# A change to a kernel

A Trainium2 kernel in raw Bass. Each change is traced through the code before it is run; then its result is given, and at the end why.

## The inputs

From the reference program:

~~~python
D_MODEL = 1024
BATCH = 1
SEQ = 256
DEPTH = 1
CHUNK = 64
Q_BLOCK = 128
DA_HEADS = 8
DA_HEAD_DIM = 64
SB_HEADS = 16
SB_HEAD_DIM = 64
DA_QK = DA_HEADS * DA_HEAD_DIM
DA_V = DA_HEADS * 2 * DA_HEAD_DIM
SB_W = SB_HEADS * SB_HEAD_DIM
IN_SIZES = (DA_QK, DA_QK, DA_QK, DA_QK, DA_V, SB_W, SB_W, SB_W, D_MODEL, D_MODEL)
IN_COLS = sum(IN_SIZES)
N_EXPERTS = 32
TOP_K = 4
D_EXPERT = D_MODEL
SWIGLU_LIMIT = 7.0
SWIGLU_ALPHA = 1.702
EXPERT_BLOCK = 256
EPS = 1e-6
kernel_name = "hybrid_diffattn_stickbreak_moe_adaln"
_drawn_inputs = setup_inputs
def setup_inputs(seed: int = 0) -> dict:
    key = jax.random.key(seed)
    ks = jax.random.split(key, 24)
    f32 = jnp.float32
    D, E, F = D_MODEL, N_EXPERTS, D_EXPERT
    nrm = lambda k, shape, s: jax.random.normal(k, shape, f32) * s
    return {
        "x": nrm(ks[0], (BATCH, SEQ, D), 1.0),
        "c": nrm(ks[1], (BATCH, D), 1.0),
        "w_ada": nrm(ks[2], (DEPTH, D, 6 * D), 0.5 * D ** -0.5),
        "b_ada": nrm(ks[3], (DEPTH, 6 * D), 0.02),
        "norm1_g": 1.0 + nrm(ks[4], (DEPTH, D), 0.02),
        "w_in": nrm(ks[5], (DEPTH, D, IN_COLS), D ** -0.5),
        "lam_q1": nrm(ks[6], (DEPTH, DA_HEAD_DIM), 0.1),
        "lam_k1": nrm(ks[7], (DEPTH, DA_HEAD_DIM), 0.1),
        "lam_q2": nrm(ks[8], (DEPTH, DA_HEAD_DIM), 0.1),
        "lam_k2": nrm(ks[9], (DEPTH, DA_HEAD_DIM), 0.1),
        "subln_g": 1.0 + nrm(ks[10], (DEPTH, 2 * DA_HEAD_DIM), 0.02),
        "w_pa": nrm(ks[11], (DEPTH, DA_V, D), DA_V ** -0.5),
        "w_pb": nrm(ks[12], (DEPTH, SB_W, D), SB_W ** -0.5),
        "w_o": nrm(ks[13], (DEPTH, D, D), D ** -0.5),
        "norm2_g": 1.0 + nrm(ks[14], (DEPTH, D), 0.02),
        "router_w": nrm(ks[15], (DEPTH, D, E), D ** -0.5),
        "router_b": nrm(ks[16], (DEPTH, E), 0.01),
        "w_gu": nrm(ks[17], (DEPTH, E, D, 2 * F), D ** -0.5),
        "b_gu": nrm(ks[18], (DEPTH, E, 2 * F), 0.02),
        "w_down": nrm(ks[19], (DEPTH, E, F, D), F ** -0.5),
        "b_down": nrm(ks[20], (DEPTH, E, D), 0.02),
        "final_g": 1.0 + nrm(ks[21], (D,), 0.02),
    }
def setup_inputs(seed=0):
    import zlib
    import numpy as np
    out = dict(_drawn_inputs(seed))
    spreads = {}
    factors = {'norm1_g': 3.512,
     'lam_q1': 4.032,
     'lam_k2': 8.0,
     'subln_g': 10.862,
     'b_gu': 8.0,
     'b_down': 34.804,
     'final_g': 20.578,
     'norm2_g': 3.26,
     'router_b': 4.493}
    for name, (base, spread) in spreads.items():
        noise = np.random.default_rng([zlib.crc32(name.encode()), seed]).standard_normal(out[name].shape)
        drawn = base * np.exp(spread * noise) if base else spread * noise
        out[name] = __import__('jax').numpy.asarray(drawn.astype(out[name].dtype))
    for name, factor in factors.items():
        out[name] = (out[name] * factor).astype(out[name].dtype)
    return out
~~~

## The kernel

This version passes the check below. Parts that the changes do not touch are left out, as marked.

~~~python
import math
from contextlib import ExitStack
import concourse.bass as bass
import numpy as np
from concourse import mybir
F32 = mybir.dt.float32
I32 = mybir.dt.int32
ALU = mybir.AluOpType
ACT = mybir.ActivationFunctionType
AX = mybir.AxisListType
P = 128
D = 1024
T = 256
KT = D // P
TT = T // P
DH = 64
DAH, SBH = 8, 16
CHUNKMASK = 64
NE, TOPK = 32, 4
# ... lines 20 to 25 left out
ADA_COLS = 2048
# ... lines 27 to 33 left out
CAP = 64
FCAP = 32
FURTHER_BLOCKS = (T - CAP) // FCAP
# ... lines 37 to 40 left out
class Order:
    def __init__(self, engine, sem):
        self.engine, self.sem, self.base, self.steps = engine, sem, 0, 0
    def then(self, instruction):
        instruction.then_inc(self.sem, 1)
        self.steps += 1
        self.engine.wait_ge(self.sem, self.base + self.steps)
    def start_at(self, base):
        self.base, self.steps = base, 0
def build(nc, x, c, w_ada, b_ada, norm1_g, w_in, lam_q1, lam_k1, lam_q2, lam_k2, subln_g, w_pa, w_pb, w_o,
          norm2_g, router_w, router_b, w_gu, b_gu, w_down, b_down, final_g, out):
    ctx = ExitStack()
    with ctx:
        def sb(name, shape, dt=F32):
            return ctx.enter_context(nc.sbuf_tensor(name, shape, dt))
# ... lines 56 to 71 left out
        xres = sb("xres", [P, TT, D])
        xn = sb("xn", [P, TT, D])
        scratch = sb("scratch", [P, 5120])
        at = [0]
        def part(n):
# ... lines 77 to 79 left out
        da_s = part(4 * 384).rearrange("p (b m n) -> p b m n", b=2, m=2)
        sb_t = part(2 * 384).rearrange("p (b n) -> p b n", b=2)
# ... lines 82 to 84 left out
        sb_l = part(3 * 384).rearrange("p (b n) -> p b n", b=3)
        sb_a = part(3 * 384).rearrange("p (b n) -> p b n", b=3)
        dist = part(384)
# ... lines 88 to 92 left out
        xT = part(512).rearrange("p (j a s) -> p j a s", j=4, a=2)
        g_sb = part(512).rearrange("p (j a s) -> p j a s", j=4, a=2)
        sig = part(512).rearrange("p (j a s) -> p j a s", j=4, a=2)
        u_sb = part(512).rearrange("p (j a s) -> p j a s", j=4, a=2)
        act_sb = part(512).rearrange("p (j a s) -> p j a s", j=4, a=2)
        x_raw, g_raw, u_raw, y_sb, g2b = part(512), part(512), part(512), part(512), part(512)
        lg, r_a, r_b = (scratch[:, 3072 + 64 * n:3136 + 64 * n].rearrange("p (t e) -> p t e", t=TT)
# ... lines 100 to 111 stand in the diff
        neg_ones, neg_tri = back[:, 0:P], back[:, P:2 * P]
        vec = sb("vec", [P, R_END])
        bgu = sb("bgu", [P, NE, 16])
        mod = sb("mod", [P, 48])
        a1 = sb("a1", [P, KT])
        a2 = sb("a2", [P, KT])
        lam = sb("lam", [P, 4])
        nsub = sb("nsub", [P, 1])
        stat = sb("stat", [P, 8])
        smax = sb("smax", [P, 2, 4])
        ssum = sb("ssum", [P, 2, 4])
        srec = sb("srec", [P, 2, 4])
        osq = sb("osq", [P, 16])
        rw_sb = sb("rw_sb", [P, KT, NE])
        rb_sb = sb("rb_sb", [1, NE])
        shift = sb("shift", [P, NE])
        top8 = sb("top8", [P, TT, 8])
        r1 = sb("r1", [P, TT, NE + 1])
        sel = sb("sel", [P, TT, NE])
        gates = sb("gates", [P, TT, NE])
        over = sb("over", [NE, FURTHER_BLOCKS + 1])
        passes_f = sb("passes_f", [1, 2, NE])
        passes = sb("passes", [1, 2, NE], I32)
        small = sb("small", [P, 8])
        first_of = ident[:, 0:P:32]
        vt = xn[0:R_END, 0, 0:P]
        vt_pairs = xn[0:12, 1, 0:2 * P]
        fgb = xn[:, 0, :]
        bgu_rows = gu_ring[:, 11, 0:512]
        bank = [ctx.enter_context(nc.psum_tensor(f"bank{n}", [P, 512], F32)) for n in range(8)]
        slot_in = [sem(f"slot_in{n}") for n in range(16)]
# ... lines 143 to 217 left out
        passes_ready = sem("passes_ready")
# ... lines 219 to 223 left out
        xraw_ready = sem("xraw_ready")
        takenT_done = sem("takenT_done")
        xTe_ready = sem("xTe_ready")
# ... lines 227 to 232 left out
        act_ready = sem("act_ready")
        back_done = sem("back_done")
        back_ready = sem("back_ready")
# ... lines 236 to 238 left out
        f_onehot = sem("f_onehot")
        f_gated = sem("f_gated")
        f_taken = sem("f_taken")
        f_xraw = sem("f_xraw")
        f_takenT = sem("f_takenT")
        f_xT_ready = sem("f_xT_ready")
        f_gu_done = sem("f_gu_done")
# ... lines 246 to 251 left out
        f_act = sem("f_act")
# ... lines 253 to 255 left out
        f_added = sem("f_added")
        f_own = sem("f_own")
        f_mark = sem("f_mark")
# ... lines 259 to 266 left out
        def wait_group(eng, group, h):
            chunk = 2 * group + h
            eng.wait_ge(slot_in[group_slots(group)[h]], (chunk // 8 + 1) * 16)
        USES = [7] * 4 + [8] * 4 + [0] * 8
# ... lines 271 to 283 stand in the diff
            return 28 + 2 * n
        def turn_pa(half):
# ... lines 286 to 292 left out
        def _(sp):
            def load_gu(expert, half, j):
                first = 8 * half + 2 * j
                sp.dma_start(gu_ring[:, first:first + 2, :].rearrange("p r n -> p (r n)"),
                             w_gu[0, bass.ds(expert, 1), j * 2 * P:(j + 1) * 2 * P, :]
                             .rearrange("a (p r) n -> p (a r n)", r=2)).then_inc(slot_in[first], 16)
            def load_down(expert, a):
                sp.dma_start(down_ring[:, 2 * a:2 * a + 2, :].rearrange("p s n -> p (s n)"),
                             w_down[0, bass.ds(expert, 1), a * 4 * P:(a + 1) * 4 * P, :]
                             .rearrange("a (p r) n -> p (a r n)", r=4)).then_inc(down_in[a], 16)
            def load_group_chunk(n, h):
                w, g = GROUPS[n]
                slot = group_slots(n)[h]
                sp.dma_start(group_chunk(n, h), weights[w][0, h * 512:(h + 1) * 512, g * CW:(g + 1) * CW]
                             .rearrange("(k p) n -> p k n", p=P)).then_inc(slot_in[slot], 16)
            weights = {"in": w_in, "pa": w_pa, "pb": w_pb, "o": w_o}
            for a in range(2):
                for kt in range(KT):
                    if (a, kt) == (0, 2):
                        for rows_, src in ((slice(R_C, R_N1), c[0, :].rearrange("(r f) -> r f", f=P)),
# ... lines 313 to 316 left out
                            sp.dma_start(xn[rows_, 0, 0:P], src).then_inc(small_in, 16)
                    sp.dma_start(ada_chunk(kt, a), w_ada[0, kt * P:(kt + 1) * P, 0:ADA_COLS]
# ... lines 319 to 321 left out
            for n, (w, g) in enumerate(GROUPS):
                if n < 2:
                    continue
                if n == len(GROUPS) - 1:
                    sp.wait_ge(sbpv_done, SBH)
                    for half in range(2):
                        sp.dma_start(y_sb[64 * half:64 * half + NE, :], b_down[0, :, half * 512:(half + 1) * 512]
# ... lines 329 to 332 left out
                if n >= 4:
                    former = GROUPS[n - 4]
                    if former[0] == "ada":
                        sp.wait_ge(ada_read, 2 * (former[1] - 4) + 2)
                    else:
                        sp.wait_ge(filled, 2 * FILL[former] + 2)
                if n == 4:
                    sp.dma_start(bgu_rows, b_gu[0, :, :].rearrange("e (x f) -> (e x) f", f=4 * P)).then_inc(bgu_in, 16)
                    sp.dma_start(rw_sb[:].rearrange("p (j r) e -> p j (r e)", r=2),
                                 router_w[0, :, :].rearrange("(j p r) e -> p j (r e)", p=P, r=2)).then_inc(router_in, 16)
                    sp.dma_start(rb_sb[:], router_b[0:1, :]).then_inc(router_in, 16)
                for h in range(2):
                    slot = group_slots(n)[h]
                    if w == "ada":
                        kt, cols = 2 * (g % 4) + h, slice(g // 4 * ADA_COLS, (g // 4 + 1) * ADA_COLS)
                        sp.dma_start(gu_ring[:, slot, :], w_ada[0, kt * P:(kt + 1) * P, cols]).then_inc(slot_in[slot], 16)
                    else:
                        load_group_chunk(n, h)
            for j in range(4):
                if j == 2:
                    sp.wait_ge(merged_ready, 4)
                    for pair in (2, 3):
                        load_gu(1, 1, pair)
                if j < 3:
                    sp.wait_ge(filled, 2 * (len(FILL) - 3 + j))
                else:
                    sp.wait_ge(mixed_done, 4)
                load_gu(0, 0, j)
            sp.wait_ge(x1_ready, 4)
# ... lines 362 to 374 stand in the diff
                load_item_gu(n * 2 + 1, 1)
                load_item_down(n * 2)
# ... lines 377 to 381 left out
            with sp.Fori(TOGETHER // 2 + 1, PAIRS) as n:
# ... lines 383 to 385 left out
            sp.wait_ge(taken_done, NE + 1)
            sp.dma_start(fgb, final_g.partition_broadcast(P)).then_inc(fg_in, 16)
            for tt in range(TT):
                sp.wait_ge(out_ready, tt + 1)
                sp.dma_start(out[0, tt * P:(tt + 1) * P, :], xres[:, tt, :]).then_inc(out_done, 16)
            sp.wait_ge(out_done, 16 * TT)
        @block.gpsimd
        def _(pool):
            own = Order(pool, pool_own)
            def tri(m, fill, keep_when, base, step, channel):
                return nc.gpsimd.affine_select(out=m, in_=m, compare_op=keep_when, fill=fill, base=base,
                                               pattern=[[step, P]], channel_multiplier=channel)
            nc.gpsimd.memset(ones[:], 1.0).then_inc(consts, 1)
            own.then(nc.gpsimd.memset(ident[:], 0.0))
            tri(ident[:], 1.0, ALU.not_equal, 0, -1, 1).then_inc(consts, 1)
            nc.gpsimd.iota(dist[:, 0:128], pattern=[[-1, 128]], base=0, channel_multiplier=1,
                           allow_small_or_imprecise_dtypes=True).then_inc(consts, 1)
            nc.gpsimd.iota(dist[:, 128:384], pattern=[[-1, 256]], base=P, channel_multiplier=1,
# ... lines 404 to 410 stand in the diff
            tri(neg_tri, 0.0, ALU.is_ge, 0, -1, 1).then_inc(consts, 1)
            own.then(nc.gpsimd.memset(before[:], 1.0))
            tri(before[:], 0.0, ALU.is_gt, 0, 1, -1).then_inc(consts, 1)
            def causal(m):
                v = m.rearrange("p (a n) -> p a n", a=3)[:, 0:3:2, :]
                return nc.gpsimd.affine_select(out=v, in_=v, compare_op=ALU.is_gt, fill=0.0, base=0,
                                               pattern=[[0, 2], [1, P]], channel_multiplier=-1)
# ... lines 418 to 425 left out
        def _(act):
            own = Order(act, act_own)
            A = nc.scalar.activation
            for row, a, b in ((R_LQ, lam_q1, lam_q2), (R_LK, lam_k1, lam_k2)):
                act.dma_start(xn[row:row + 1, 0, 0:DH], a[0:1, :]).then_inc(small_in, 16)
                act.dma_start(xn[row:row + 1, 0, DH:P], b[0:1, :]).then_inc(small_in, 16)
# ... lines 432 to 434 left out
            act.dma_start(xres[:, :, :], x[0, :, :].rearrange("(t p) n -> p t n", p=P)).then_inc(x_in, 16)
            nc.scalar.preload_act_table(ACT.Sqrt)
            act.wait_ge(x_in, 16)
            for tt in range(TT):
                A(hT[:, 4 * tt:4 * tt + 4, :], xres[:, tt, :].rearrange("p (k t) -> p k t", k=4), ACT.Square,
                  accum_out=stat[:, tt:tt + 1]).then_inc(sq_done, 1)
            act.wait_ge(ms_ready, 1)
            A(stat[:, 4:6], stat[:, 2:4], ACT.Sqrt).then_inc(root_ready, 1)
            act.wait_ge(lam_done, 1)
            for n in range(2):
                A(lam[:, n:n + 1], bank[(7, 4)[n]][:, 256:257], ACT.Exp).then_inc(lam_exp, 1)
            def copy_rows(part_):
                act.wait_ge(ada_summed, part_)
                A(rows[part_], bank[5][:, :], ACT.Copy).then_inc(rows_ready, 1)
            act.wait_ge(ada_first, 1)
            A(rows[0][:, 0:T], bank[5][:, 0:T], ACT.Copy).then_inc(rows_ready, 1)
# ... lines 451 to 456 left out
            def empty(g, h, turn):
# ... lines 458 to 468 left out
                A(dst, src, ACT.Copy, scale=scale).then_inc(emptied, 1)
            def differential(s):
# ... lines 471 to 479 left out
                if s >= 3:
# ... lines 481 to 484 left out
                    A(da_wT[:, h % 2, :], bank[6][:, 0:384], ACT.Copy).then_inc(wT_ready, 1)
# ... lines 486 to 495 left out
            A(osq[:], osq[:], ACT.Sqrt).then_inc(root_ready, 1)
            nc.scalar.preload_act_table_set("natural_log_exp_and_others")
            def weigh(h):
# ... lines 499 to 501 left out
                A(sb_a[:, h % 3, :], bank[2 + h % 4][:, 0:384], ACT.Exp).then_inc(sbw_ready, 1)
            def log_part(h):
                act.wait_ge(absz_ready, h + 1)
                own.then(A(sb_t[:, h % 2, :], sb_t[:, h % 2, :], ACT.Exp))
                A(sb_t[:, h % 2, :], sb_t[:, h % 2, :], ACT.Ln, bias=1.0).then_inc(ln_ready, 1)
            for s in range(24):
# ... lines 508 to 515 left out
                if s in (7, 9, 11, 13):
                    n = (s - 7) // 2
                    act.wait_ge(oaT_done, n + 1)
                    A(oaT[:, 2 * n:2 * n + 2, :].rearrange("p k t -> p (k t)"), bank[turn_oaT(n) % 2][:, :], ACT.Copy,
                      scale=nsub[:, 0:1]).then_inc(emptied, 1)
                if s == 19:
                    for n in range(2):
                        act.wait_ge(g1b_done, n + 1)
                        A(g1b[:, n * 512:(n + 1) * 512], bank[turn_g1b(n) % 2][:, :], ACT.Copy).then_inc(emptied, 1)
# ... lines 525 to 530 left out
                if s == SBH + 2:
                    act.wait_ge(emptied, EMPTIED_HT + turn_gate(7) + 1)
                    for i in range(2):
                        A(gateT[:, i, :, :], gateT[:, i, :, :], ACT.Sigmoid).then_inc(sigmoid_ready, 1)
            act.wait_ge(g2b_done, 1)
            A(g2b, bank[TURN_G2B % 2][:, :], ACT.Copy).then_inc(emptied, 1)
            for tt in range(TT):
                act.wait_ge(xT_done, 5 + 2 * tt)
                A(x1T[:, 0:4, tt * P:(tt + 1) * P], bank[(2, 0)[tt]][:, :].rearrange("p (k t) -> p k t", k=4), ACT.Copy
                  ).then_inc(x1T_low, 1)
                act.wait_ge(x1_ready, 2 * tt + 2)
                A(xn[:, tt, :], xres[:, tt, :], ACT.Square, accum_out=stat[:, tt:tt + 1]).then_inc(sq_done, 1)
                act.wait_ge(ms_ready, 3 + tt)
                A(stat[:, 4 + tt:5 + tt], stat[:, 2 + tt:3 + tt], ACT.Sqrt).then_inc(root_ready, 1)
            for tt in range(TT):
                act.wait_ge(top_ready, tt + 1)
                A(r_b[:, tt, :], lg[:, tt, :], ACT.Exp, bias=small[:, tt:tt + 1]).then_inc(gexp_ready, 1)
            def copy_back(item):
                act.wait_ge(back_done, item + 2)
                A(back[:], bank[5][:, 0:T], ACT.Copy).then_inc(back_ready, 1)
# ... lines 551 to 554 left out
            def in_blocks(columns):
                return columns.rearrange("s (j p) -> s j p", p=P)
            def copy_taken(item):
# ... lines 558 to 563 stand in the diff
                A(sig, g_sb, ACT.Sigmoid, scale=ALPHA).then_inc(sig_ready, 1)
                act.wait_ge(gu_used, item * 8 + 8)
# ... lines 566 to 577 stand in the diff
            copy_taken(0)
            copy_back(-1)
# ... lines 580 to 586 stand in the diff
                act.wait_ge(given_added, NE * 4 + 2 * tt + 2)
                A(xn[:, 1, :] if tt else scratch[:, 0:D], xres[:, tt, :], ACT.Square, accum_out=stat[:, tt:tt + 1]
                  ).then_inc(sq_done, 1)
                act.wait_ge(ms_ready, 5 + tt)
                A(stat[:, 4 + tt:5 + tt], stat[:, 2 + tt:3 + tt], ACT.Sqrt).then_inc(root_ready, 1)
        @block.vector
        def _(dve):
            own = Order(dve, dve_own)
            V = nc.vector
            def root_mean(n, tiles_done):
                dve.wait_ge(sq_done, 2 * tiles_done)
                V.tensor_scalar(stat[:, 2:4], stat[:, 0:2], 1.0 / D, EPS, ALU.mult, ALU.add).then_inc(ms_ready, 1)
# ... lines 599 to 610 left out
            V.tensor_copy(c_cols, vec[:, R_C:R_C + KT].unsqueeze(2).to_broadcast([P, KT, 32])).then_inc(vec_ready, 1)
# ... lines 612 to 614 left out
            for tt in range(TT):
                V.tensor_scalar(xn[:, tt, :], xres[:, tt, :], stat[:, 6 + tt:7 + tt], None, ALU.mult
# ... lines 617 to 619 left out
            own.then(V.tensor_scalar(lam[:, 2:3], lam[:, 2:3], -LAM_INIT, None, ALU.add))
# ... lines 621 to 624 left out
            def first_norm(a):
# ... lines 626 to 629 left out
                V.scalar_tensor_tensor(a1[:, 4 * a:4 * a + 4], mod[:, M_SC1 + 4 * a:M_SC1 + 4 * a + 4], 1.0,
                                       vec[:, R_N1 + 4 * a:R_N1 + 4 * a + 4], op0=ALU.add, op1=ALU.mult).then_inc(mod_ready, 1)
# ... lines 632 to 662 left out
            def combine(h):
# ... lines 664 to 670 left out
                dve.wait_ge(dve_own, own.base + own.steps)
# ... lines 672 to 712 left out
            V.tensor_scalar(osq[:], osq[:], 1.0 / (2 * DH), EPS, ALU.mult, ALU.add).then_inc(ms_ready, 1)
# ... lines 714 to 728 left out
            V.tensor_tensor(oav, oav, osq[:].unsqueeze(2).to_broadcast([P, 16, P]), ALU.mult).then_inc(oa_ready, 1)
            for pair in range(SBH // 2 + 2):
# ... lines 731 to 737 left out
                if pair == 0:
                    dve.wait_ge(cols_done, ADA_PARTS + 1)
                    own.then(V.tensor_tensor(mod[:, 16:48], bank[7][:, 16:48], vec[:, R_ADA + 16:R_ADA + 48], ALU.add))
                    V.scalar_tensor_tensor(a2[:], mod[:, M_SC2:M_SC2 + 8], 1.0, vec[:, R_N2:R_N2 + 8],
                                           op0=ALU.add, op1=ALU.mult).then_inc(mod_ready, 1)
# ... lines 743 to 747 left out
                if pair >= 2:
                    dve.wait_ge(sbpv_done, 2 * pair - 2)
                    V.tensor_copy(obT[:, pair - 2, :], bank[6 + pair % 2][:, 0:T]).then_inc(obT_ready, 1)
# ... lines 751 to 766 left out
            for n in range(4):
# ... lines 768 to 772 left out
                V.tensor_tensor(dst, dst, tmp[:, n % 2, :], ALU.add).then_inc(merged_ready, 1)
# ... lines 774 to 776 left out
            V.tensor_tensor(shift[:], shift[:], bank[1][:, KT * NE:(KT + 1) * NE], ALU.add).then_inc(shift_ready, 1)
            dve.wait_ge(shift_ready, 1)
            def route(tt):
# ... lines 780 to 783 left out
                V.tensor_scalar(small[:, tt:tt + 1], top8[:, tt, 0:1], -1.0, None, ALU.mult).then_inc(top_ready, 1)
# ... lines 785 to 788 left out
                own.then(V.tensor_tensor_scan(r1[:, tt, 0:NE], r_a[:, tt, :], ones[:, 0:NE],
                                              small[:, 2 + tt:3 + tt], op0=ALU.add, op1=ALU.mult))
                own.then(V.scalar_tensor_tensor(r_a[:, tt, :], r1[:, tt, 0:NE], TOPK + 0.5, r_a[:, tt, :],
                                                op0=ALU.is_lt, op1=ALU.mult))
                V.tensor_tensor(sel[:, tt, :], sel[:, tt, :], r_a[:, tt, :], ALU.add).then_inc(sel_ready, 1)
                dve.wait_ge(sel_ready, tt + 1)
            def add_mixed(n):
                tt, cols = n // 2, slice((n % 2) * 512, (n % 2 + 1) * 512)
# ... lines 797 to 799 left out
                own.then(V.tensor_tensor(tmp[:, n % 2, :], bank[(0, 1, 6, 7)[n]][:, :], g1b[:, cols], ALU.mult))
                V.tensor_tensor(xres[:, tt, cols], xres[:, tt, cols], tmp[:, n % 2, :], ALU.add).then_inc(x1_ready, 1)
            def rank(tt):
                dve.wait_ge(rank_done, tt + 1)
                own.then(V.scalar_tensor_tensor(r1[:, tt, 0:NE], bank[2 + tt][:, 0:NE], 1.0, sel[:, tt, :],
                                                op0=ALU.add, op1=ALU.mult))
            def pick_first(tt):
                return V.tensor_scalar(onehot[:, tt, :], iota[:], r1[:, tt, 0:1], None, ALU.is_equal)
            add_mixed(0)
            add_mixed(1)
            for tt in range(TT):
# ... lines 811 to 814 left out
                V.tensor_scalar(stat[:, 2 + tt:3 + tt], stat[:, tt:tt + 1], 1.0 / D, EPS, ALU.mult, ALU.add
# ... lines 816 to 818 left out
                V.tensor_scalar(xn[:, tt, :], xres[:, tt, :], stat[:, 6 + tt:7 + tt], None, ALU.mult
# ... lines 820 to 823 left out
                if tt == 0:
                    add_mixed(3)
                    V.memset(r1[:, :, NE:NE + 1], 0.0)
                    rank(0)
                    pick_first(0).then_inc(first_picked, 1)
# ... lines 829 to 835 stand in the diff
            own.then(V.tensor_tensor(r_b[:], r_b[:], sel[:], ALU.mult))
            own.then(V.tensor_reduce(small[:, 4:6], r_b[:], AX.X, ALU.add))
            own.then(V.reciprocal(small[:, 6:8], small[:, 4:6]))
            V.memset(gated[:], 0.0)
            own.then(V.tensor_tensor(gates[:, :, 0:NE], r_b[:], small[:, 6:8].unsqueeze(2).to_broadcast([P, TT, NE]), ALU.mult))
            own.then(V.tensor_copy(gated[:, :, 0, 0:NE], gates[:, :, 0:NE]))
            V.tensor_copy(gated[:, :, 1, 0:NE], gates[:, :, 0:NE]).then_inc(gated_ready, 1)
            def pick(item):
                for tt in range(TT):
                    last = V.tensor_scalar(onehot[:, tt, :], iota[:], r1[:, tt, bass.ds(item, 1)], None, ALU.is_equal)
# ... lines 846 to 848 left out
            def take(item):
                dve.wait_ge(takenT_done, item + 1)
                own.then(V.tensor_tensor(xT, blocks(6), wide(a2[:, :]), ALU.mult))
                V.tensor_tensor(xT, xT, wide(mod[:, M_SH2:M_SH2 + 8]), ALU.add).then_inc(xTe_ready, 1)
            def blocks(b):
                return bank[b][:, :].rearrange("p (j a s) -> p j a s", j=4, a=2)
            def wide(t):
                return t.rearrange("p (a j) -> p j a", a=2).unsqueeze(3).to_broadcast([P, 4, 2, CAP])
            dve.wait_ge(passes_done, 1)
            own.then(V.tensor_copy(passes_f[:].rearrange("p a e -> p (a e)"), bank[3][0:1, 0:2 * NE]))
            V.tensor_copy(passes[:], passes_f[:]).then_inc(passes_ready, 1)
            take(0)
            dve.wait_ge(bdown_in, 32)
            dve.wait_ge(emptied, EMPTIED_HT + TURN_G2B + 1)
            V.tensor_tensor(y_sb, y_sb, g2b, ALU.mult).then_inc(y_ready, 1)
            def add_given(item):
                for n in range(4):
                    tt, half = n // 2, n % 2
                    cols = slice(half * 512, (half + 1) * 512)
# ... lines 868 to 873 stand in the diff
                for tt in range(TT):
                    for a in range(2):
                        last = V.tensor_scalar(gated[:, tt, a, :], iota[:], r1[:, tt, bass.ds(item, 1)],
                                               gates[:, tt, bass.ds(item, 1)], ALU.is_equal, ALU.mult)
                        if 2 * tt + a < 3:
                            own.then(last)
# ... lines 880 to 885 stand in the diff
                dve.wait_ge(gmin_ready, item + 1)
                dve.wait_ge(sig_ready, item + 1)
                own.then(V.tensor_tensor(sig, sig, g_sb, ALU.mult))
                dve.wait_ge(uT_done, item + 1)
                for a in range(2):
                    u, u_bias = u_sb[:, :, a, :], bias[:, 8 + 4 * a:12 + 4 * a].unsqueeze(2).to_broadcast([P, 4, CAP])
                    own.then(V.tensor_tensor(u, blocks(3)[:, :, a, :], u_bias, ALU.add))
# ... lines 893 to 898 stand in the diff
            further_own = Order(dve, f_own)
            FURTHER = 1 + 1 + 1 + 1 + 1
            def further(expert, b, k):
                f = further_own
                dve.wait_ge(f_mark, k + 1)
                f.start_at(k * FURTHER)
                bias = bgu[:, bass.ds(expert, 1), :].rearrange("p e r -> p (e r)")
                def by_rows(t):
                    return t.rearrange("p (a j) -> p j a", a=2).unsqueeze(3).to_broadcast([P, 4, 2, FCAP])
                def by_quarters(t):
                    return t.rearrange("p (q c) -> p c q", c=2).unsqueeze(3).to_broadcast([P, 2, 4, FCAP])
# ... lines 910 to 927 stand in the diff
                f.then(V.tensor_tensor(u, raw[:, :, 2:4, :], by_rows(bias[:, 8:16]), ALU.add))
                f.then(V.tensor_scalar(u, u, LIMIT, -LIMIT, ALU.min, ALU.max))
# ... lines 930 to 936 stand in the diff
                for n in range(4):
# ... lines 938 to 953 stand in the diff
            dve.wait_ge(fg_in, 16)
            for tt in range(TT):
                dve.wait_ge(sq_done, 5 + tt)
                V.tensor_scalar(stat[:, 2 + tt:3 + tt], stat[:, tt:tt + 1], 1.0 / D, EPS, ALU.mult, ALU.add
# ... lines 958 to 961 left out
                V.scalar_tensor_tensor(xres[:, tt, :], xres[:, tt, :], stat[:, 6 + tt:7 + tt], fgb,
                                       op0=ALU.mult, op1=ALU.mult).then_inc(out_ready, 1)
        @block.tensor
        def _(pe):
# ... lines 966 to 968 left out
            nc.tensor.transpose(bank[7][:, 0:R_END], vt, ident[0:R_END, 0:R_END]).then_inc(vecT_done, 1)
            pe.wait_ge(pairs_in, 32)
            for r in range(2):
                last = nc.tensor.transpose(bank[5][:, 12 * r:12 * r + 12], vt_pairs[:, r:2 * P:2], ident[0:12, 0:12])
# ... lines 973 to 978 left out
            def ada_products(kt, chunk):
                for q in range(4):
                    last = M(bank[5][32 * q:32 * q + 32, 0:T], c_cols[:, kt, :], chunk[:, q // 2, q % 2 * T:(q % 2 + 1) * T],
# ... lines 982 to 990 left out
            def ada_columns(part_):
                pe.wait_ge(rows_ready, part_ + 1)
                for q in (0, 2):
                    in_pairs = 4 * part_ + q in (M_SH2 // 4, M_SC2 // 4)
                    for blk in range(4):
                        cols = slice(16 * part_ + 4 * q + blk, 16 * part_ + 4 * q + blk + 5, 4)
                        first = 2 * P * (blk // 2) + blk % 2
# ... lines 998 to 1025 left out
            def project(g, h, b, turn):
# ... lines 1027 to 1039 left out
                cols = slice((2 * h + b) * P, (2 * h + b + 1) * P)
# ... lines 1041 to 1045 left out
            def differential(s):
                if s < DAH:
# ... lines 1048 to 1050 left out
                    for n in range(2):
                        for i in range(2):
                            part = slice(64 * i, 64 * i + 64)
# ... lines 1054 to 1056 left out
                            else:
                                M(bank[2 + i][:, 128:384], q[:, P:T], k, start=True, stop=True).then_inc(scores_done, 1)
# ... lines 1059 to 1066 left out
                if s >= 4:
# ... lines 1068 to 1072 left out
                    cols = slice(h * P, (h + 1) * P)
                    M(dst[:, 0:128], wt[:, 0:P], v_sb[:, 0, 0, cols], start=True, stop=True)
                    M(dst[:, 128:256], wt[:, P:2 * P], v_sb[:, 0, 0, cols], start=True, stop=False)
                    M(dst[:, 128:256], wt[:, 2 * P:3 * P], v_sb[:, 0, 1, cols], start=False, stop=True).then_inc(pv_done, 1)
# ... lines 1077 to 1115 left out
            def heads_z(pair):
# ... lines 1117 to 1123 left out
                for n in range(2):
                    for i in range(2):
                        h, part = 2 * pair + i, slice(64 * i, 64 * i + 64)
# ... lines 1127 to 1140 left out
            def heads_values(pair):
# ... lines 1142 to 1148 left out
                for n in range(2):
                    for i in range(2):
                        h = 2 * pair + i
                        dst = bank[6 + pair % 2][64 * i:64 * i + 64, :]
                        a, cols = sb_a[:, h % 3, :], slice(h * DH, (h + 1) * DH)
# ... lines 1154 to 1229 left out
            def transpose_x1(tt, half, b):
                pe.wait_ge(x1_ready, 2 * tt + half + 1)
                for n in range(4):
                    first = half * 512 + (n // 2) * 2 * P + n % 2
# ... lines 1234 to 1274 left out
            def take(item, tiles=range(TT), early=False):
# ... lines 1276 to 1279 left out
                for tt in tiles:
                    for a in range(2):
                        last = M(bank[4][64 * a:64 * a + 64, :], onehot[:, tt, :], xn[:, tt, a * 512:(a + 1) * 512],
# ... lines 1283 to 1285 left out
            def transposes(b, src):
                for j in range(4):
                    last = nc.tensor.transpose(bank[b][:, j * P:(j + 1) * P], src[:, j * P:(j + 1) * P], ident[:])
                return last
            def take_transposed(item):
                pe.wait_ge(xraw_ready, item + 1)
                transposes(6, x_raw).then_inc(takenT_done, 1)
            def way_back(item):
                pe.wait_ge(gated_ready, item + 2)
                for tt in range(TT):
                    last = nc.tensor.transpose(bank[5][:, tt * P:(tt + 1) * P],
                                               gated[:, tt, :, :].rearrange("p a s -> p (a s)"), ident[:])
                last.then_inc(back_done, 1)
            def give(item):
                pe.wait_ge(y_ready, item + 2)
                pe.wait_ge(back_ready, item + 2)
                for n in range(4):
                    tt, a = n // 2, n % 2
                    rows_ = slice(64 * a, 64 * a + 64)
# ... lines 1305 to 1310 stand in the diff
                        a = f % 2
                        last = M(bank[f // 2][64 * a:64 * a + 64, :], xT[:, kt % 4, kt // 4, :],
# ... lines 1313 to 1318 left out
                for kt in range(KT):
                    if kt % 2 == 0:
                        pe.wait_ge(slot_in[8 * half + kt], fills * 16 + 16 * USES[8 * half + kt])
# ... lines 1322 to 1333 left out
                take(item + 1, (0,))
                pe.wait_ge(raw_ready, item * 2 + 2)
# ... lines 1336 to 1341 stand in the diff
                    if kt % (KT // 2) == 0:
                        pe.wait_ge(act_ready, item * 2 + (1 + 2 * kt // KT))
                    if kt % 4 == 0:
                        pe.wait_ge(down_in[kt // 4], item * 16 + 16)
                    for a in range(2):
                        last = M(bank[7][64 * a:64 * a + 64, :], act_sb[:, kt % 4, kt // 4, :],
                                 down_ring[:, kt // 2, (kt % 2) * D + a * 512:(kt % 2) * D + (a + 1) * 512],
                                 start=kt == 0, stop=kt == KT - 1, skip_group_check=True)
# ... lines 1350 to 1377 stand in the diff
                                 start=kt == 0, stop=kt == KT - 1, skip_group_check=True)
                last.then_inc(f_gu_done, 1)
                pe.wait_ge(f_raw, k + 1)
                transposes(2, g_raw).then_inc(f_guT_done, 1)
                pe.wait_ge(y_ready, expert + 1)
                pe.wait_ge(f_act, k + 1)
                for kt in range(KT):
                    if kt % 4 == 0:
# ... lines 1386 to 1392 stand in the diff
                pe.wait_ge(f_back_ready, k + 1)
                pe.wait_ge(f_y_ready, k + 1)
# ... lines 1395 to 1404 stand in the diff
            for tt in range(TT):
                last = M(bank[0][0:NE, 0:1], sel[:, tt, :], ones[:, 0:1], start=tt == 0, stop=tt == TT - 1)
# ... lines 1407 to 1410 left out
            M(bank[3][0:1, 0:NE], over[:, FURTHER_BLOCKS:FURTHER_BLOCKS + 1], ident[0:NE, 0:NE], start=True, stop=True)
            M(bank[3][0:1, NE:2 * NE], over[:, FURTHER_BLOCKS:FURTHER_BLOCKS + 1], before[0:NE, 0:NE], start=True, stop=True).then_inc(passes_done, 1)
            way_back(-1)
            take_transposed(0)
# ... lines 1415 to 1421 stand in the diff
        "w_o", "norm2_g", "router_w", "router_b", "w_gu", "b_gu", "w_down", "b_down", "final_g"]
def kernel(**inputs):
# ... lines 1424 to 1431 left out
    args.append(nc.dram_tensor("out", (1, T, D), F32, kind="ExternalOutput").ap())
    build(nc, *args)
    return run_bass_kernel_spmd(nc, [arrays], core_ids=[0]).results[0]["out"]
~~~

## The check

Each version is built for the chip and then run in the instruction-level simulator with its race detector on. The run must end, and the outputs must be finite and agree with the reference within bounds. A version can fail by a data race, a semaphore race, a deadlock, NaN or inf, wrong values, a read of memory that it has not written, or a refusal by the build. The simulator fills memory that was never written with NaN and refuses most reads of bytes that still belong to an earlier tile. The race detector takes semaphore waits and drains, with what follows from them, as order. Queue order serves between TensorE's matmuls and transposes, except in the row-tile case below; on another engine it does not order a compute instruction's write after an earlier compute instruction's read, whatever the distance. It also counts as data races, when nothing orders them, two engines on one PSUM bank and 32-partition quadrant, reads included; two matmuls from different row tiles of one tiling mode into one bank and quadrant; and two Pool instructions in which different Q7 cores both read or both write the same 16 partitions, the cores being counted from each operand's start partition. A wait on an engine's compute instruction covers its earlier compute instructions. Most reads of SBUF or PSUM bytes last written under another tensor's name are refused, padding included.

## Change 1, to the kernel above

~~~diff
--- before.py
+++ after.py
@@ -100,12 +100,15 @@
                         for n in range(3))
         f_xT = u_sb.rearrange("p j a s -> p (j a s)")[:, 0:KT * FCAP].rearrange("p (c q s) -> p c q s", c=2, q=4)
         f_y = g_raw
-        f_back = u_raw[:, 0:T]
+        f_back, f_x = u_raw[:, 0:T], u_raw[:, T:T + 2 * P]
+        f_act_sb = g_sb[:, :, :, FCAP:2 * FCAP]
         ident = sb("ident", [P, P])
         ones = sb("ones", [P, P])
         before = sb("before", [P, P])
         iota = sb("iota", [P, CAP])
-        pass_start = sb("pass_start", [P, FURTHER_BLOCKS])
+        pass_start = sb("pass_start", [P, FURTHER_BLOCKS + 1])
+        f_pick = sb("f_pick", [P, TT, FCAP])
+        f_gates = sb("f_gates", [P, TT, 2, 2 * FCAP])
         onehot = sb("onehot", [P, TT, CAP])
         gated = sb("gated", [P, TT, 2, CAP])
         back = sb("back", [P, T])
@@ -271,13 +274,17 @@
         def ada_chunk(kt, a):
             chunk = down_ring[:, kt, :] if kt < 4 else gu_ring[:, 7 + kt, :]
             return chunk.rearrange("p (q n) -> p q n", q=2)[:, :, a * CW:(a + 1) * CW]
-        def further_passes(eng, expert, one_pass):
-            count = eng.value_load(passes[0:1, 0, bass.ds(expert, 1)], min_val=0, max_val=FURTHER_BLOCKS)
+        def further_count(eng, expert):
+            return eng.value_load(passes[0:1, 0, bass.ds(expert, 1)], min_val=0, max_val=FURTHER_BLOCKS)
+        def further_passes(eng, expert, count, one_pass):
             with eng.If(count > 0):
                 before_it = eng.value_load(passes[0:1, 1, bass.ds(expert, 1)], min_val=0, max_val=T * TOPK // FCAP)
-                with eng.Fori(0, FURTHER_BLOCKS) as b:
-                    with eng.If(count > b):
-                        one_pass(b, before_it + b)
+                with eng.Fori(0, 2) as part:
+                    with eng.If(count > part * (FURTHER_BLOCKS // 2)):
+                        with eng.Fori(0, FURTHER_BLOCKS // 2) as n:
+                            b = part * (FURTHER_BLOCKS // 2) + n
+                            with eng.If(count > b):
+                                one_pass(b, before_it + b)
         def turn_gate(half):
             return 24 + half + max(0, half - 3)
         def turn_oaT(n):
@@ -362,13 +369,17 @@
             sp.wait_ge(g2b_done, 1)
             load_gu(1, 1, 1)
             def load_item_gu(item, half):
+                passes_made = sp.value_load(passes[0:1, 1, bass.ds(item - 1, 1)], min_val=0, max_val=T * TOPK // FCAP)
                 for j in range(4):
                     sp.wait_ge(gu_used, item * 8 + (2 * j - 14))
+                    if j == 0:
+                        sp.wait_ge(f_gu_done, passes_made + 1)
                     load_gu(item, half, j)
             def load_item_down(item):
                 for a in range(2):
                     sp.wait_ge(down_used, item * 2 + (a - 1))
                     load_down(item, a)
+            sp.wait_ge(passes_ready, 1)
             load_item_gu(2, 0)
             load_item_down(1)
             with sp.Fori(1, TOGETHER // 2) as n:
@@ -404,7 +415,7 @@
                            allow_small_or_imprecise_dtypes=True).then_inc(consts, 1)
             nc.gpsimd.iota(iota[:], pattern=[[1, CAP]], base=1, channel_multiplier=0,
                            allow_small_or_imprecise_dtypes=True).then_inc(consts, 1)
-            nc.gpsimd.iota(pass_start[:], pattern=[[FCAP, FURTHER_BLOCKS]], base=CAP, channel_multiplier=0,
+            nc.gpsimd.iota(pass_start[:], pattern=[[FCAP, FURTHER_BLOCKS + 1]], base=CAP, channel_multiplier=0,
                            allow_small_or_imprecise_dtypes=True).then_inc(consts, 1)
             nc.gpsimd.memset(neg_ones, -1.0).then_inc(consts, 1)
             own.then(nc.gpsimd.memset(neg_tri, -1.0))
@@ -558,6 +569,7 @@
                 act.wait_ge(taken_done, item + 1)
                 A(x_raw.rearrange("s (b r p) -> s b r p", b=2, r=2), by_pairs(bank[4][:, :]), ACT.Copy).then_inc(xraw_ready, 1)
             def expert(item):
+                count = further_count(act, item)
                 act.wait_ge(g_done, item + 1)
                 A(in_blocks(g_raw), by_fours(bank[0][:, :]), ACT.Copy).then_inc(raw_ready, 1)
                 act.wait_ge(gmin_ready, item + 1)
@@ -566,12 +578,13 @@
                 A(in_blocks(u_raw), by_fours(bank[1][:, :]), ACT.Copy).then_inc(raw_ready, 1)
                 copy_taken(item + 1)
                 copy_back(item)
+                further_passes(act, item, count, further)
             def further(b, k):
                 act.wait_ge(f_taken, k + 1)
-                A(in_blocks(x_raw[:, 0:2 * P]), bank[4][:, 0:2 * P].rearrange("s (p r) -> s r p", r=2), ACT.Copy).then_inc(f_xraw, 1)
+                A(in_blocks(f_x), bank[4][:, 0:2 * P].rearrange("s (p r) -> s r p", r=2), ACT.Copy).then_inc(f_xraw, 1)
                 act.wait_ge(f_back_done, k + 1)
                 A(f_back, bank[5][:, 0:T], ACT.Copy).then_inc(f_back_ready, 1)
-                act.wait_ge(f_gu_done, k + 1)
+                act.wait_ge(f_gu_done, k + 2)
                 A(in_blocks(g_raw), by_fours(bank[0][:, :]), ACT.Copy).then_inc(f_raw, 1)
                 act.wait_ge(f_gmin, k + 1)
                 A(sig[:, :, :, 0:FCAP], g_sb[:, :, :, 0:FCAP], ACT.Sigmoid, scale=ALPHA).then_inc(f_sig, 1)
@@ -580,7 +593,6 @@
             act.wait_ge(passes_ready, 1)
             nc.scalar.preload_act_table(ACT.Sigmoid)
             with act.Fori(0, NE) as n:
-                further_passes(act, n, further)
                 expert(n)
             A(small[:, 0:1], stat[:, 4:5], ACT.Sqrt)
             for tt in range(TT):
@@ -829,7 +841,7 @@
             rank(1)
             pick_first(1).then_inc(onehot_ready, 1)
             dve.wait_ge(counts_done, 1)
-            own.then(V.tensor_scalar(over[:, 0:FURTHER_BLOCKS], pass_start[0:NE, :], bank[0][0:NE, 0:1], None, ALU.is_lt))
+            own.then(V.tensor_scalar(over[:, 0:FURTHER_BLOCKS], pass_start[0:NE, 0:FURTHER_BLOCKS], bank[0][0:NE, 0:1], None, ALU.is_lt))
             V.tensor_reduce(over[:, FURTHER_BLOCKS:FURTHER_BLOCKS + 1], over[:, 0:FURTHER_BLOCKS], AX.X, ALU.add
                             ).then_inc(over_ready, 1)
             dve.wait_ge(gexp_ready, 2)
@@ -868,6 +880,15 @@
                     dve.wait_ge(given_done, item * 4 + (n + 5))
                     V.tensor_tensor(xres[:, tt, cols], xres[:, tt, cols], bank[4 + n][:, :], ALU.add
                                     ).then_inc(given_added, 1)
+            def further_pick(expert, first, made):
+                for tt in range(TT):
+                    V.tensor_scalar(f_pick[:, tt, :], iota[:, 0:FCAP], first,
+                                    r1[:, tt, bass.ds(expert, 1)], ALU.add, ALU.is_equal).then_inc(f_onehot, 1)
+                dve.wait_ge(f_onehot, made * 2 + 2)
+                for tt in range(TT):
+                    V.tensor_scalar(f_gates[:, tt, :, :].rearrange("p a (k s) -> p (a k) s", k=2),
+                                    f_pick[:, tt, :].unsqueeze(1).to_broadcast([P, 4, FCAP]),
+                                    gates[:, tt, bass.ds(expert, 1)], None, ALU.mult).then_inc(f_gated, 1)
             def expert(item):
                 bias = bgu[:, bass.ds(item, 1), :].rearrange("p e r -> p (e r)")
                 dve.wait_ge(back_ready, item + 1)
@@ -880,6 +901,8 @@
                 last.then_inc(gated_ready, 1)
                 pick(item + 1)
                 add_given(item - 1)
+                further_pick(item, pass_start[:, 0:1], item)
+                count = further_count(dve, item)
                 dve.wait_ge(gT_done, item + 1)
                 own.then(V.tensor_tensor(g_sb, blocks(2), wide(bias[:, 0:8]), ALU.add))
                 V.tensor_scalar(g_sb, g_sb, LIMIT, None, ALU.min).then_inc(gmin_ready, 1)
@@ -893,6 +916,7 @@
                     own.then(V.tensor_scalar(u, u, LIMIT, -LIMIT, ALU.min, ALU.max))
                     V.scalar_tensor_tensor(act_sb[:, :, a, :], u, 1.0, sig[:, :, a, :], op0=ALU.add, op1=ALU.mult
                                            ).then_inc(act_ready, 1)
+                further_passes(dve, item, count, lambda b, k: further(item, b, k))
                 take(item + 1)
                 dve.wait_ge(down_used, item * 2 + 2)
                 V.tensor_tensor(y_sb, bank[7][:, :], g2b, ALU.mult).then_inc(y_ready, 1)
@@ -910,18 +934,11 @@
                 taken = bank[6][:, 0:KT * FCAP].rearrange("p (c q s) -> p c q s", c=2, q=4)
                 raw = bank[2][:, :].rearrange("p (j f s) -> p j f s", j=4, f=4)
                 g, u, sg = g_sb[:, :, :, 0:FCAP], u_sb[:, :, :, 0:FCAP], sig[:, :, :, 0:FCAP]
-                for tt in range(TT):
-                    V.tensor_scalar(onehot[:, tt, 0:FCAP], iota[:, 0:FCAP], pass_start[:, bass.ds(b, 1)],
-                                    r1[:, tt, bass.ds(expert, 1)], ALU.add, ALU.is_equal).then_inc(f_onehot, 1)
-                dve.wait_ge(f_onehot, k * 2 + 2)
-                dve.wait_ge(back_ready, expert + 1)
-                for tt in range(TT):
-                    V.tensor_scalar(gated[:, tt, :, :].rearrange("p a (k s) -> p (a k) s", k=2),
-                                    onehot[:, tt, 0:FCAP].unsqueeze(1).to_broadcast([P, 4, FCAP]),
-                                    gates[:, tt, bass.ds(expert, 1)], None, ALU.mult).then_inc(f_gated, 1)
+                dve.wait_ge(act_ready, expert * 2 + 2)
                 dve.wait_ge(f_takenT, k + 1)
                 f.then(V.tensor_tensor(f_xT, taken, by_quarters(a2[:, :]), ALU.mult))
                 V.tensor_tensor(f_xT, f_xT, by_quarters(mod[:, M_SH2:M_SH2 + 8]), ALU.add).then_inc(f_xT_ready, 1)
+                further_pick(expert, pass_start[:, bass.ds(b + 1, 1)], expert + k + 1)
                 dve.wait_ge(f_guT_done, k + 1)
                 f.then(V.tensor_tensor(g, raw[:, :, 0:2, :], by_rows(bias[:, 0:8]), ALU.add))
                 V.tensor_scalar(g, g, LIMIT, None, ALU.min).then_inc(f_gmin, 1)
@@ -930,7 +947,7 @@
                 dve.wait_ge(f_gmin, k + 1)
                 dve.wait_ge(f_sig, k + 1)
                 f.then(V.tensor_tensor(sg, sg, g, ALU.mult))
-                V.scalar_tensor_tensor(act_sb[:, :, :, 0:FCAP], u, 1.0, sg, op0=ALU.add, op1=ALU.mult).then_inc(f_act, 1)
+                V.scalar_tensor_tensor(f_act_sb, u, 1.0, sg, op0=ALU.add, op1=ALU.mult).then_inc(f_act, 1)
                 assert f.steps == FURTHER
                 dve.wait_ge(f_down_done, k + 1)
                 V.tensor_tensor(f_y, bank[7][:, :], g2b, ALU.mult).then_inc(f_y_ready, 1)
@@ -938,16 +955,16 @@
                     tt, half = n // 2, n % 2
                     cols = slice(half * 512, (half + 1) * 512)
                     dve.wait_ge(f_given, k * 4 + (n + 1))
-                    V.tensor_tensor(xres[:, tt, cols], xres[:, tt, cols], bank[4 + n][:, :], ALU.add).then_inc(f_added, 1)
+                    V.tensor_tensor(xres[:, tt, cols], xres[:, tt, cols], bank[n][:, :], ALU.add).then_inc(f_added, 1)
                 dve.wait_ge(f_added, k * 4 + 4)
                 V.memset(small[:, 7:8], 0.0).then_inc(f_mark, 1)
             PER = 3 + 1 + 1 + 1 + 2 * 2 + 1
             start = own.steps
             dve.wait_ge(passes_ready, 1)
             V.memset(small[:, 7:8], 0.0).then_inc(f_mark, 1)
+            V.memset(small[:, 6:7], 0.0).then_inc(f_gu_done, 1)
             with dve.Fori(0, NE) as n:
                 own.start_at(n * PER + start)
-                further_passes(dve, n, lambda b, k: further(n, b, k))
                 expert(n)
                 assert own.steps == PER
             add_given(NE - 1)
@@ -1305,6 +1322,7 @@
                     M(bank[4 + n][:, :], back[rows_, tt * P:(tt + 1) * P], y_sb[rows_, :], start=True, stop=True
                       ).then_inc(given_done, 1)
             def expert(item, half, fills):
+                count = further_count(pe, item)
                 pe.wait_ge(xTe_ready, item + 1)
                 def gate_up(kt, parts):
                     for f in parts:
@@ -1336,6 +1354,7 @@
                 transposes(3, u_raw).then_inc(uT_done, 1)
                 take(item + 1, (1,))
                 way_back(item)
+                further_passes(pe, item, count, lambda b, k: further(item, half, fills, k))
                 for kt in range(KT):
                     if kt == KT // 2:
                         take_transposed(item + 1)
@@ -1350,28 +1369,27 @@
                     if kt % 4 == 3:
                         last.then_inc(down_used, 1)
             def further(expert, half, fills, k):
-                pe.wait_ge(xTe_ready, expert + 1)
-                pe.wait_ge(back_ready, expert + 1)
-                pe.wait_ge(f_onehot, k * 2 + 2)
+                pe.wait_ge(xraw_ready, expert + 2)
+                pe.wait_ge(f_onehot, (expert + k) * 2 + 2)
                 for tt in range(TT):
                     for q in range(4):
-                        last = M(bank[4][FCAP * q:FCAP * (q + 1), 0:2 * P], onehot[:, tt, 0:FCAP],
+                        last = M(bank[4][FCAP * q:FCAP * (q + 1), 0:2 * P], f_pick[:, tt, :],
                                  xn[:, tt, q * 2 * P:(q + 1) * 2 * P], start=tt == 0, stop=tt == TT - 1,
                                  skip_group_check=True)
                 last.then_inc(f_taken, 1)
-                pe.wait_ge(f_gated, k * 2 + 2)
+                pe.wait_ge(f_gated, (expert + k) * 2 + 2)
+                pe.wait_ge(back_ready, expert + 2)
                 for tt in range(TT):
                     last = nc.tensor.transpose(bank[5][:, tt * P:(tt + 1) * P],
-                                               gated[:, tt, :, :].rearrange("p a s -> p (a s)"), ident[:])
+                                               f_gates[:, tt, :, :].rearrange("p a s -> p (a s)"), ident[:])
                 last.then_inc(f_back_done, 1)
                 pe.wait_ge(f_xraw, k + 1)
                 for c in range(2):
-                    last = nc.tensor.transpose(bank[6][:, c * P:(c + 1) * P], x_raw[:, c * P:(c + 1) * P], ident[:])
+                    last = nc.tensor.transpose(bank[6][:, c * P:(c + 1) * P], f_x[:, c * P:(c + 1) * P], ident[:])
                 last.then_inc(f_takenT, 1)
+                pe.wait_ge(f_mark, k + 1)
                 pe.wait_ge(f_xT_ready, k + 1)
                 for kt in range(KT):
-                    if kt % 2 == 0:
-                        pe.wait_ge(slot_in[8 * half + kt], fills * 16 + 16 * USES[8 * half + kt])
                     for f in range(4):
                         last = M(bank[0][FCAP * f:FCAP * (f + 1), :], f_xT[:, kt % 2, kt // 2, :],
                                  gu_ring[:, 8 * half + kt, f * 512:(f + 1) * 512],
@@ -1386,7 +1404,7 @@
                         pe.wait_ge(down_in[kt // 4], expert * 16 + 16)
                     for a in range(2):
                         row = 64 * a + FCAP * (kt % 2)
-                        last = M(bank[7][row:row + FCAP, :], act_sb[:, kt % 4, kt // 4, 0:FCAP],
+                        last = M(bank[7][row:row + FCAP, :], f_act_sb[:, kt % 4, kt // 4, :],
                                  down_ring[:, kt // 2, (kt % 2) * D + a * 512:(kt % 2) * D + (a + 1) * 512],
                                  start=kt < 2, stop=kt >= KT - 2, skip_group_check=True)
                 last.then_inc(f_down_done, 1)
@@ -1395,10 +1413,8 @@
                 for n in range(4):
                     tt, a = n // 2, n % 2
                     rows_ = slice(64 * a, 64 * a + 64)
-                    M(bank[4 + n][:, :], f_back[rows_, tt * P:(tt + 1) * P], f_y[rows_, :], start=True, stop=True
+                    M(bank[n][:, :], f_back[rows_, tt * P:(tt + 1) * P], f_y[rows_, :], start=True, stop=True
                       ).then_inc(f_given, 1)
-                pe.wait_ge(f_added, k * 4 + 4)
-                nc.tensor.transpose(bank[2][:, 0:P], ident[:], ident[:])
             take(0, (0,), early=True)
             keep_busy(3, 6)
             rank(1)
@@ -1415,7 +1431,6 @@
             pe.wait_ge(passes_ready, 1)
             with pe.Fori(0, PAIRS) as n:
                 for half in range(2):
-                    further_passes(pe, n * 2 + half, lambda b, k: further(n * 2 + half, half, n + 1, k))
                     expert(n * 2 + half, half, n + 1)
             give(NE - 1)
 _INS = ["x", "c", "w_ada", "b_ada", "norm1_g", "w_in", "lam_q1", "lam_k1", "lam_q2", "lam_k2", "subln_g", "w_pa", "w_pb",
~~~

### Trace

1. Hunks in order.
 - Tiles: `f_x` is columns 256:512 of `u_raw`, `f_act_sb` is columns 32:64 of `g_sb`, `pass_start` is 7 wide, and `f_pick` and `f_gates` are new.
 - `further_count` and `further_passes`: the count is loaded separately, and `Fori(0, 6)` becomes 2 by 3.
 - SP: waits `passes_ready`, loads `passes_made`, waits `f_gu_done`.
 - Pool: the iota has 7 columns.
 - Act: the passes run at the end of `expert`, into `f_x`, with `f_gu_done` at `k + 2`.
 - DVE: `over` takes six columns, `further_pick` is new, passes run before `take(item + 1)`, and the given banks are 0 to 3. A memset increments `f_gu_done` once.
 - PE: passes run after `way_back(item)`, with new waits. The `slot_in` wait, the `f_added` wait and a dummy transpose go.

2. Bounds and legality. FURTHER_BLOCKS = (256-64)/32 = 6. `b = part * 3 + n` gives 0,1,2 and 3,4,5, each guarded by `count > b`. `pass_start[:, bass.ds(b + 1, 1)]` reaches column 6 of 7, and Pool fills all seven. `f_x` ends at 512, the width of `u_raw`. The new VectorE operations read SBUF tensors with [P, 1] fp32 scalars, which the Trainium skill's page on VectorE scalar operands allows (two of one dtype). New SBUF is 2*32*4 + 2*2*64*4 + 4 = 1284 bytes per partition. The left-out tiles prevent a total.

3. Is `f_gu_done` sound with two engines incrementing it? DVE increments it before its loop. PE increments it after `pe.wait_ge(f_xT_ready, k + 1)`, which a later DVE instruction raises, so DVE's increment is first. Pass k brings the value to k + 2, and Act waits for `k + 2`. On SP, `before` keeps row < column, so `passes[.., 1, item-1]` counts passes of experts 0 to item-2. Slots of item's half last held item-2, so `passes_made + 1` is exactly the needed count. For item 2 it is passes of expert 0. This closes.

4. Can SP's `passes_ready` wait deadlock? `passes_ready` comes from routing (`passes_done`, then two copies), before any expert weights beyond those already loaded. No cycle appears in the printed lines.

5. PE against the PSUM readers in a pass.
 - Bank 4 is written after `xraw_ready, expert + 2`, when Act has copied the next take. Bank 5 is written after `back_ready, expert + 2`. `add_given(item - 1)` reads banks 4 to 7 on DVE before `further_pick`. PE's `f_onehot` wait at `(expert + k) * 2 + 2` therefore covers those reads.
 - Banks 0 to 3: the given products use them, and DVE adds them before `f_mark`. The next pass's gate-up waits `f_mark, k + 1`. After the last pass, the next expert waits `xTe_ready`, raised by DVE's `take` after the passes.
 - Bank 7: `f_y_ready` precedes the main down products. These orders hold.

6. SBUF reuse. Act's write of `f_x` waits `f_taken`, later on PE than `transposes(3, u_raw)`. `f_act_sb` lies in `g_sb` columns that the main part has finished with once `act_ready` stands at `expert * 2 + 2`. `f_xT` in `u_sb` follows the same wait. `act_sb` stays untouched until the main down products. `f_gates` is overwritten in a pass after `f_takenT`, which PE raises after its `f_gates` transposes.

7. Now the counts on `f_onehot`. Each `further_pick` gives two increments. It is called once per expert and once per pass. Its own wait is `dve.wait_ge(f_onehot, made * 2 + 2)`, between the two writes of `f_pick` and the two multiplies that read it.
 - Expert 0, first pick: made = 0, wait 2, value after the pick 2. Exact.
 - Suppose expert 0 has two passes. k=0: made = 1, wait 4, value 4. k=1: made = 2, wait 6, value 6. Exact.
 - Expert 1, first pick: `further_pick(item, pass_start[:, 0:1], item)` passes made = 1, so it waits for 4. The value is already 6 before the pick and becomes 8 only when its two writes finish.
 - PE for expert 1, k=2, waits (1+2)*2+2 = 8. That confirms 8 as the right number and shows DVE's constant to be short by twice the passes made earlier.

8. Does something else order the write and the read? Between `V.tensor_scalar(f_pick[:, tt, :], ...)` and `V.tensor_scalar(f_gates...)` there is only that wait. It is already met, by an increment from an earlier pick. Neither `own.then` nor a drain instruction lies between. The Trainium skill's VectorE page warns that the pipeline DRAIN does not make a same-engine read after write safe without a semaphore. The tt=1 write is the second last instruction before its reader. The tt=0 write is followed at once by the tt=1 write and then by its own reader. Under the check, queue order on VectorE is no order here, so both pairs race on `f_pick`.

9. When does it show? It needs one pass made before some later expert, that is, an expert with more than 64 of the 256 tokens. The mean load is 256*4/32 = 32, so this depends on the drawn routing, which the printed lines do not settle. Without passes, made = item is exact throughout. The split into two `Fori` loops inside `If(count > 0)` and the pick made ahead for the next pass pay off only where passes do run. That suggests they run on these inputs. After the first pass, every later expert, pass or no pass, has the short wait.

10. Remaining places. Overwriting `f_pick` in a new pick comes after earlier reads for `f_gates`, and the many `own.then` or `f.then` waits in between cover those. PE reads of `f_pick` precede `f_takenT`, awaited before the next pick. `PER` and `FURTHER` keep their step counts, since `further_pick` uses neither Order. The removed `slot_in` wait is covered by the same expert's own gate-up waits on PE. The removed `f_added` wait is replaced by `f_mark`.

11. Weighing. One fault was found: the first pick's wait ignores earlier passes, leaving `f_pick` read with no order after its write. If any expert before the last overflows 64 tokens, the detector should report it at the next expert, ahead of any value error. If no expert overflows, the version would likely pass. The forecast is a data race on `f_pick`.

Verdict before the run: it fails with a data race (chance of passing: 24 in 100).

### Result

The version failed with a data race.

~~~text
RaceCondition: Single-core race (core 0)
READ(f_pick) without proper synchronization with prior op WRITE(f_pick) which is DVE instruction #1003, but this READ is only synchronized with DVE instructions through #997.
Prior Instruction I-1758 : DVE TensorScalarPtr out=[dt.float32@f_pick_set:[[64, 128], [1, 32]]] in=[dt.float32@iota_set:[[64, 128], [1, 32]], dt.float32@pass_start_set:[[7, 128], [1, 1]], dt.float32@r1_set:R[DVE_tmp_1693][[66, 128], [1, 1]]] op0=AluOpType.add reverse0=False op1=AluOpType.is_equal reverse1=False apply_transpose=False is_tensor_scalar_addr=False is_scalar_tensor_tensor=False is_tensor_tensor_scan=False negate_second_output=False  update:S[f_onehot]++1
Current Instruction I-1765 : DVE TensorScalarPtr wait:S[f_onehot]>=R[DVE_tmp_1762] out=[dt.float32@f_gates_set:[[256, 128], [1, 128]]] in=[dt.float32@f_pick_set:[[64, 128], [0, 4], [1, 32]], dt.float32@gates_set:R[DVE_tmp_1695][[64, 128], [1, 1]]] op0=AluOpType.mult reverse0=False op1=AluOpType.bypass reverse1=False apply_transpose=False is_tensor_scalar_addr=False is_scalar_tensor_tensor=False is_tensor_tensor_scan=False negate_second_output=False  update:S[f_gated]++1
~~~

## Trying a fix

Steps 7 and 8 found it: I-1765, waiting on `f_onehot`, is ordered only through DVE #997, not #1003, the `f_pick` write I-1758. Its unindexed `pass_start` marks the first pick; `item` must include earlier passes. Separately, `fgb` must await the last expert's moved passes.

~~~diff
--- before.py
+++ after.py
@@ -395,5 +395,5 @@
                     load_item_gu(n * 2 + half, half)
                     load_item_down(n * 2 + half)
-            sp.wait_ge(taken_done, NE + 1)
+            sp.wait_ge(down_used, NE * 2)
             sp.dma_start(fgb, final_g.partition_broadcast(P)).then_inc(fg_in, 16)
             for tt in range(TT):
@@ -902,5 +902,6 @@
                 pick(item + 1)
                 add_given(item - 1)
-                further_pick(item, pass_start[:, 0:1], item)
+                passes_made = dve.value_load(passes[0:1, 1, bass.ds(item, 1)], min_val=0, max_val=T * TOPK // FCAP)
+                further_pick(item, pass_start[:, 0:1], item + passes_made)
                 count = further_count(dve, item)
                 dve.wait_ge(gT_done, item + 1)
~~~

With the exclusive prefix of passes added, the first pick waits for exactly its own two increments, and the pass picks already agree. The SP line matters if expert 31 has passes: they read `xn` after its last take, and `down_used` at 64 follows them on PE. Another register on DVE and a fault in the passes hidden so far are the risks; the other printed counts agree, so passing is likelier than not. Chance of passing: 77 in 100.

The patched version passed the check.

The run confirms that the counted-in passes end the race on `f_pick`; the patched version was not run on a chip. The second hunk, on VectorE, cures the fault and keeps the whole change. The SP hunk was not tested alone, and takes `taken_done` to be raised in `take`, where the increment is left out. It gives up an overlap: `final_g` now loads after the last down products, passes or none.

## Why change 1 failed

The rule comes from the check: queue order on VectorE does not order this read after the write, so a drain, or a wait from which the write's completion follows, such as one that counts the increment of the write or of a later VectorE compute instruction, must stand between them. Before the change, only passes picked, so `k * 2 + 2` counted every pick.

Chip harm is unclear and not run. The Trainium skill's VectorE page denies that the DRAIN makes such a read safe, but one intervening VectorE instruction removed the staleness measured. Here each write has another tile's instruction between it and its reader.

The trace in hindsight. The forecast was right, by the real cause; steps 7 and 8 decided it. Step 2's missing space total and step 4's search for a cycle rested on left-out lines. Step 9 guessed that passes run on these inputs; the result settles it, since without an earlier pass the wait is exact and the race could not be reported. Step 10 did not weigh the `fgb` load against the last expert's passes, which the patched version orders.

To carry over. When one helper raises a semaphore both once per loop trip and once per data-dependent inner pass, recount each call's wait with some inner passes already made; the wait must include them or an old increment meets it.
